# Operand splitting on the Pool engine in the banded attention phase, and how it is ordered with the Pool work that follows

A Trainium2 kernel in raw Bass, reviewed for correctness before it was run.

## The reference

~~~python
import math
import jax, jax.numpy as jnp
from jax import lax
import numpy as np
D_MODEL = 1024
BATCH = 1
SEQ = 1024
DEPTH = 2
DEC_BATCH = 1
DEC_SEQ = 32
PAST_LEN = 2048
CHUNK = 64
EPS = 1e-6
DH = 64
H_A = D_MODEL // (2 * DH)
A_W = H_A * DH
H_I = 8
D_I = 64
K_TOP = 256
QBLK = 64
N_BUCKETS = 32
T5_MAX_DIST = 1024
DK_B = 128
DV_B = 128
H_B = D_MODEL // (2 * DV_B)
B_KW = H_B * DK_B
B_VW = H_B * DV_B
H_C = D_MODEL // DH
C_W = H_C * DH
C_BACK = 8
C_WIN = C_BACK * CHUNK
REL_CLIP = 128
D_FF = ((-(-8 * D_MODEL // 3) + 255) // 256) * 256
N_EVEN = (DEPTH + 1) // 2
N_ODD = DEPTH // 2
EVEN_SIZES = (A_W, A_W, A_W, H_I * D_I, D_I, H_I, B_KW, B_KW, B_VW, B_VW)
EVEN_IN = sum(EVEN_SIZES)
kernel_name = "hybrid_streaming_dsa_hgrn2_chunkband"
F32 = jnp.float32
def _split(z, sizes):
    out, off = [], 0
    for s in sizes:
        out.append(z[..., off:off + s])
        off += s
    return out
def _rmsnorm(x, g):
    xf = x.astype(F32)
    y = xf * lax.rsqrt(jnp.mean(xf * xf, axis=-1, keepdims=True) + EPS)
    return (y * g.astype(F32)).astype(x.dtype)
def _adaln(c, w_ada, b_ada):
    mod = jnp.einsum('bd,de->be', jax.nn.silu(c), w_ada) + b_ada
    return jnp.split(mod, 6, axis=-1)
def _modulate(x, g, shift, scale):
    return _rmsnorm(x, g) * (1 + scale[:, None]) + shift[:, None]
def _swiglu(h, wg, wu, wd):
    a = jnp.einsum('btd,df->btf', h, wg)
    b = jnp.einsum('btd,df->btf', h, wu)
    return jnp.einsum('btf,fd->btd', jax.nn.silu(a) * b, wd)
def _t5_bucket(rel):
    nb = N_BUCKETS // 2
    max_exact = nb // 2
    base = jnp.where(rel > 0, nb, 0)
    n = jnp.abs(rel)
    large = max_exact + (jnp.log(jnp.maximum(n, 1).astype(F32) / max_exact)
                         / math.log(T5_MAX_DIST / max_exact) * (nb - max_exact)).astype(jnp.int32)
    large = jnp.minimum(large, nb - 1)
    return base + jnp.where(n < max_exact, n, large)
def _dsa_attend(q, qi, wi, k, v, ki, q_pos, k_pos, t5_table, k_sel):
    B, T = q.shape[:2]
    blk = min(QBLK, T)
    nb = T // blk
    def blocks(a):
        return jnp.moveaxis(a.reshape(B, nb, blk, *a.shape[2:]), 1, 0)
    k_chunk = k_pos // CHUNK
    def one_block(xs):
        qb, qib, wb, pb = xs
        s = jnp.einsum('bthd,bsd->bths', qib, ki).astype(F32) * (D_I ** -0.5)
        score = jnp.einsum('bth,bths->bts', wb.astype(F32) * (H_I ** -0.5), jax.nn.relu(s))
        q_chunk = pb // CHUNK
        adm = k_chunk[None, :] <= q_chunk[:, None]
        score = jnp.where(adm[None], score, -jnp.inf)
        _, idx = lax.top_k(score, k_sel)
        ks = jax.vmap(lambda kk, ii: kk[ii])(k, idx)
        vs = jax.vmap(lambda vv, ii: vv[ii])(v, idx)
        sel_pos = k_pos[idx]
        valid = (sel_pos // CHUNK) <= q_chunk[None, :, None]
        bias = t5_table[_t5_bucket(sel_pos - pb[None, :, None])]
        logits = (jnp.einsum('bthd,btkhd->bhtk', qb, ks).astype(F32) * (DH ** -0.5)
                  + jnp.moveaxis(bias, -1, 1).astype(F32))
        logits = jnp.where(valid[:, None], logits, -jnp.inf)
        p = jax.nn.softmax(logits, axis=-1)
        return jnp.einsum('bhtk,btkhd->bthd', p.astype(vs.dtype), vs)
    out = lax.map(one_block, (blocks(q), blocks(qi), blocks(wi), q_pos.reshape(nb, blk)))
    return jnp.moveaxis(out, 0, 1).reshape(B, T, H_A, DH)
def _hgrn2_chunk(S0, xs):
    q, k, v, g = xs
    T = q.shape[1]
    G = jnp.cumsum(g, axis=1)
    causal = jnp.tril(jnp.ones((T, T), dtype=bool))[None, :, :, None, None]
    decay = jnp.exp(jnp.where(causal, G[:, :, None] - G[:, None, :], -jnp.inf))
    att = jnp.einsum('bthk,btshk,bshk->bhts', q, decay, k)
    o = (jnp.einsum('bhts,bshv->bthv', att, v)
         + jnp.einsum('bthk,bhkv->bthv', q * jnp.exp(G), S0))
    G_end = G[:, -1]
    S = (jnp.exp(G_end)[..., None] * S0
         + jnp.einsum('bshk,bshv->bhkv', k * jnp.exp(G_end[:, None] - G), v))
    return S, o
def _hgrn2_scan(S0, q, k, v, g):
    B, T = q.shape[:2]
    blk = min(CHUNK, T)
    n = T // blk
    def to_chunks(a):
        return jnp.moveaxis(a.reshape(B, n, blk, *a.shape[2:]), 1, 0)
    S, o = lax.scan(_hgrn2_chunk, S0, (to_chunks(q), to_chunks(k), to_chunks(v), to_chunks(g)))
    return S, jnp.moveaxis(o, 0, 1).reshape(B, T, H_B, DV_B)
def _even_mixer(h, k_past, v_past, ki_past, S0, q_pos, k_pos, k_sel,
                w_in, w_out, t5_table, lb, g_norm):
    B, T = h.shape[:2]
    z = jnp.einsum('btd,de->bte', h, w_in)
    qa, ka, va, qi, ki, wi, qb, fb, ib, gb = _split(z, EVEN_SIZES)
    qa = qa.reshape(B, T, H_A, DH)
    ka = ka.reshape(B, T, H_A, DH)
    va = va.reshape(B, T, H_A, DH)
    qi = qi.reshape(B, T, H_I, D_I)
    if k_past is None:
        k_all, v_all, ki_all = ka, va, ki
    else:
        k_all = jnp.concatenate([k_past.astype(ka.dtype), ka], axis=1)
        v_all = jnp.concatenate([v_past.astype(va.dtype), va], axis=1)
        ki_all = jnp.concatenate([ki_past.astype(ki.dtype), ki], axis=1)
    oa = _dsa_attend(qa, qi, wi, k_all, v_all, ki_all, q_pos, k_pos, t5_table, k_sel)
    qh = jax.nn.silu(qb.astype(F32)).reshape(B, T, H_B, DK_B)
    f = lb + (1.0 - lb) * jax.nn.sigmoid(fb.astype(F32))
    kh = (1.0 - f).reshape(B, T, H_B, DK_B)
    gh = jnp.log(f).reshape(B, T, H_B, DK_B)
    vh = ib.astype(F32).reshape(B, T, H_B, DV_B)
    S, ob = _hgrn2_scan(S0.astype(F32), qh, kh, vh, gh)
    ob = ob * lax.rsqrt(jnp.mean(ob * ob, axis=-1, keepdims=True) + EPS)
    ob = ob.reshape(B, T, B_VW) * g_norm.astype(F32) * jax.nn.silu(gb.astype(F32))
    mix = jnp.concatenate([oa.reshape(B, T, A_W), ob.astype(oa.dtype)], axis=-1)
    return jnp.einsum('bte,ed->btd', mix, w_out), ka, va, ki, S
def _band_attend(q, k, v, q_pos, k_pos, rel_table):
    rel = jnp.clip(q_pos[:, None] - k_pos[None, :], -REL_CLIP, REL_CLIP) + REL_CLIP
    bias = jnp.moveaxis(rel_table[rel], -1, 0).astype(F32)
    logits = jnp.einsum('bthd,bshd->bhts', q, k).astype(F32) * (DH ** -0.5) + bias[None]
    logits = jnp.where((k_pos >= 0)[None, None, None, :], logits, -jnp.inf)
    p = jax.nn.softmax(logits, axis=-1)
    return jnp.einsum('bhts,bshd->bthd', p.astype(v.dtype), v)
def _chunk_band_prompt(q, k, v, rel_table):
    B, T = q.shape[:2]
    n = T // CHUNK
    pad = ((0, 0), (C_WIN, 0), (0, 0), (0, 0))
    kp = jnp.pad(k, pad)
    vp = jnp.pad(v, pad)
    qc = jnp.moveaxis(q.reshape(B, n, CHUNK, H_C, DH), 1, 0)
    def one_chunk(xs):
        qn, ci = xs
        start = ci * CHUNK
        kb = lax.dynamic_slice_in_dim(kp, start, C_WIN + CHUNK, axis=1)
        vb = lax.dynamic_slice_in_dim(vp, start, C_WIN + CHUNK, axis=1)
        q_pos = start + jnp.arange(CHUNK)
        k_pos = start - C_WIN + jnp.arange(C_WIN + CHUNK)
        return _band_attend(qn, kb, vb, q_pos, k_pos, rel_table)
    out = lax.map(one_chunk, (qc, jnp.arange(n)))
    return jnp.moveaxis(out, 0, 1).reshape(B, T, H_C, DH)
def _odd_project(h, w_in):
    B, T = h.shape[:2]
    z = jnp.einsum('btd,de->bte', h, w_in)
    q, k, v = _split(z, (C_W, C_W, C_W))
    return q.reshape(B, T, H_C, DH), k.reshape(B, T, H_C, DH), v.reshape(B, T, H_C, DH)
def setup_inputs(seed: int = 0) -> dict:
    key = jax.random.key(seed)
    ks = jax.random.split(key, 26)
    def nrm(k, shape, s):
        return jax.random.normal(k, shape, F32) * s
    c_buf = min(C_WIN, PAST_LEN)
    return {
        "x_prompt": nrm(ks[0], (BATCH, SEQ, D_MODEL), 1.0),
        "x_sample": nrm(ks[1], (DEC_BATCH, DEC_SEQ, D_MODEL), 1.0),
        "c_prompt": nrm(ks[2], (BATCH, D_MODEL), 1.0),
        "c_sample": nrm(ks[3], (DEC_BATCH, D_MODEL), 1.0),
        "cache_a_k": nrm(ks[4], (N_EVEN, DEC_BATCH, PAST_LEN, H_A, DH), 1.0),
        "cache_a_v": nrm(ks[5], (N_EVEN, DEC_BATCH, PAST_LEN, H_A, DH), 1.0),
        "cache_a_kidx": nrm(ks[6], (N_EVEN, DEC_BATCH, PAST_LEN, D_I), 1.0),
        "state_b": nrm(ks[7], (N_EVEN, DEC_BATCH, H_B, DK_B, DV_B), 0.5),
        "cache_c_k": nrm(ks[8], (N_ODD, DEC_BATCH, c_buf, H_C, DH), 1.0),
        "cache_c_v": nrm(ks[9], (N_ODD, DEC_BATCH, c_buf, H_C, DH), 1.0),
        "w_ada": nrm(ks[10], (DEPTH, D_MODEL, 6 * D_MODEL), 0.3 * D_MODEL ** -0.5),
        "b_ada": nrm(ks[11], (DEPTH, 6 * D_MODEL), 0.02),
        "norm_mix": 1.0 + nrm(ks[12], (DEPTH, D_MODEL), 0.05),
        "norm_ffn": 1.0 + nrm(ks[13], (DEPTH, D_MODEL), 0.05),
        "norm_final": 1.0 + nrm(ks[14], (D_MODEL,), 0.05),
        "w_in_even": nrm(ks[15], (N_EVEN, D_MODEL, EVEN_IN), D_MODEL ** -0.5),
        "w_out_even": nrm(ks[16], (N_EVEN, A_W + B_VW, D_MODEL), (A_W + B_VW) ** -0.5),
        "t5_table": nrm(ks[17], (N_BUCKETS, H_A), 0.5),
        "lb_logits": nrm(ks[18], (N_EVEN + 1, B_KW), 0.5),
        "norm_b_out": 1.0 + nrm(ks[19], (N_EVEN, B_VW), 0.05),
        "w_in_odd": nrm(ks[20], (N_ODD, D_MODEL, 3 * C_W), D_MODEL ** -0.5),
        "w_out_odd": nrm(ks[21], (N_ODD, C_W, D_MODEL), C_W ** -0.5),
        "rel_table_c": nrm(ks[22], (N_ODD, 2 * REL_CLIP + 1, H_C), 0.5),
        "w_ffn_gate": nrm(ks[23], (DEPTH, D_MODEL, D_FF), D_MODEL ** -0.5),
        "w_ffn_up": nrm(ks[24], (DEPTH, D_MODEL, D_FF), D_MODEL ** -0.5),
        "w_ffn_down": nrm(ks[25], (DEPTH, D_FF, D_MODEL), D_FF ** -0.5),
    }
def reference(x_prompt, x_sample, c_prompt, c_sample, cache_a_k, cache_a_v, cache_a_kidx, state_b,
              cache_c_k, cache_c_v, w_ada, b_ada, norm_mix, norm_ffn, norm_final, w_in_even, w_out_even,
              t5_table, lb_logits, norm_b_out, w_in_odd, w_out_odd, rel_table_c,
              w_ffn_gate, w_ffn_up, w_ffn_down):
    Bp, T = x_prompt.shape[:2]
    Bs, Ts = x_sample.shape[:2]
    P = cache_a_k.shape[2]
    c_buf = cache_c_k.shape[2]
    lb_all = jnp.cumsum(jax.nn.softmax(lb_logits.astype(F32), axis=0), axis=0)
    pos_p = jnp.arange(T)
    pos_s = P + jnp.arange(Ts)
    kpos_s = jnp.arange(P + Ts)
    cpos_s = jnp.concatenate([P - c_buf + jnp.arange(c_buf), pos_s])
    ksel_p = min(K_TOP, T // 4)
    ksel_s = min(K_TOP, (P + Ts) // 4)
    c_keep = min(C_WIN, T)
    xp, xs = x_prompt, x_sample
    akp, avp, aip, bsp, ckp, cvp = [], [], [], [], [], []
    aks, avs, ais, bss, cks, cvs = [], [], [], [], [], []
    for l in range(DEPTH):
        sh1p, sc1p, g1p, sh2p, sc2p, g2p = _adaln(c_prompt, w_ada[l], b_ada[l])
        sh1s, sc1s, g1s, sh2s, sc2s, g2s = _adaln(c_sample, w_ada[l], b_ada[l])
        hp = _modulate(xp, norm_mix[l], sh1p, sc1p)
        hs = _modulate(xs, norm_mix[l], sh1s, sc1s)
        if l % 2 == 0:
            e = l // 2
            lb = lb_all[e]
            mp, ka, va, ki, S = _even_mixer(hp, None, None, None, jnp.zeros((Bp, H_B, DK_B, DV_B), F32),
                                            pos_p, pos_p, ksel_p, w_in_even[e], w_out_even[e],
                                            t5_table, lb, norm_b_out[e])
            akp.append(ka); avp.append(va); aip.append(ki); bsp.append(S)
            ms, ka, va, ki, S = _even_mixer(hs, cache_a_k[e], cache_a_v[e], cache_a_kidx[e], state_b[e],
                                            pos_s, kpos_s, ksel_s, w_in_even[e], w_out_even[e],
                                            t5_table, lb, norm_b_out[e])
            aks.append(ka); avs.append(va); ais.append(ki); bss.append(S)
        else:
            o = l // 2
            q, k, v = _odd_project(hp, w_in_odd[o])
            op = _chunk_band_prompt(q, k, v, rel_table_c[o])
            mp = jnp.einsum('bte,ed->btd', op.reshape(Bp, T, C_W), w_out_odd[o])
            ckp.append(k[:, T - c_keep:]); cvp.append(v[:, T - c_keep:])
            q, k, v = _odd_project(hs, w_in_odd[o])
            k_all = jnp.concatenate([cache_c_k[o].astype(k.dtype), k], axis=1)
            v_all = jnp.concatenate([cache_c_v[o].astype(v.dtype), v], axis=1)
            osm = _band_attend(q, k_all, v_all, pos_s, cpos_s, rel_table_c[o])
            ms = jnp.einsum('bte,ed->btd', osm.reshape(Bs, Ts, C_W), w_out_odd[o])
            cks.append(k); cvs.append(v)
        xp = xp + g1p[:, None] * mp
        xs = xs + g1s[:, None] * ms
        hp = _modulate(xp, norm_ffn[l], sh2p, sc2p)
        hs = _modulate(xs, norm_ffn[l], sh2s, sc2s)
        xp = xp + g2p[:, None] * _swiglu(hp, w_ffn_gate[l], w_ffn_up[l], w_ffn_down[l])
        xs = xs + g2s[:, None] * _swiglu(hs, w_ffn_gate[l], w_ffn_up[l], w_ffn_down[l])
    y_prompt = _rmsnorm(xp, norm_final)
    y_sample = _rmsnorm(xs, norm_final)
    a_k_p = jnp.stack(akp); a_v_p = jnp.stack(avp); a_kidx_p = jnp.stack(aip); b_state_p = jnp.stack(bsp)
    c_k_p = jnp.stack(ckp); c_v_p = jnp.stack(cvp)
    a_k_s = jnp.stack(aks); a_v_s = jnp.stack(avs); a_kidx_s = jnp.stack(ais); b_state_s = jnp.stack(bss)
    c_k_s = jnp.stack(cks); c_v_s = jnp.stack(cvs)
    return (y_prompt, y_sample, a_k_p, a_v_p, a_kidx_p, b_state_p, c_k_p, c_v_p,
            a_k_s, a_v_s, a_kidx_s, b_state_s, c_k_s, c_v_s)
_drawn_inputs = setup_inputs
def setup_inputs(seed=0):
    import zlib
    import numpy as np
    out = dict(_drawn_inputs(seed))
    spreads = {}
    factors = {'cache_a_k': 5.438,
     'cache_a_v': 4.295,
     'cache_a_kidx': 4.522,
     'cache_c_k': 5.286,
     'cache_c_v': 4.239,
     'norm_ffn': 4.753,
     't5_table': 8.0,
     'norm_b_out': 8.0,
     'rel_table_c': 7.034}
    for name, (base, spread) in spreads.items():
        noise = np.random.default_rng([zlib.crc32(name.encode()), seed]).standard_normal(out[name].shape)
        drawn = base * np.exp(spread * noise) if base else spread * noise
        out[name] = __import__('jax').numpy.asarray(drawn.astype(out[name].dtype))
    for name, factor in factors.items():
        out[name] = (out[name] * factor).astype(out[name].dtype)
    return out
~~~

## The kernel before

This version failed with a data race:

~~~text
RaceCondition: Serialization hazard (Pool instruction with Q7 core 4 writing SBUF partitions 64-79 then Pool instruction with Q7 core 0 writing SBUF partitions 64-79): the earlier instruction is Pool instruction #808 and engine Pool is only synchronized with Pool instructions through #807 when the current instruction issues; two Q7 cores both reading, or both writing, the same 16 SBUF partitions at the same time can corrupt data and hang the Pool engine (seen on trn2 hardware). Make the Pool engine wait for the earlier instruction's completion before it issues the current one.
Earlier instruction:
I-25496 :  PL TensorTensor wait:S[pc_split_hi]>=1 out=[dt.float32r@pc_q_lo1_25337_set:[[1024, 128], [1, 512]]] in=[dt.float32@pc_q1_set:[[1024, 128], [1, 512]], dt.float32@pc_q_hi1_set:[[1024, 128], [1, 512]]] op=AluOpType.subtract  update:S[pc_split_lo]++1
Current instruction:
I-25500 :  PL Memset out=[dt.float32@pc_bias1_set+81920:[[1280, 64], [640, 2], [1, 64]]] mode=Const constant=4048155338  update:S[pc_band]++1
~~~

Parts that the change does not touch are left out, as marked.

~~~python
import math
from contextlib import ExitStack
import numpy as np
import concourse.bass as bass
from concourse import mybir
F32 = mybir.dt.float32
I32 = mybir.dt.int32
I16 = mybir.dt.int16
BF16 = mybir.dt.bfloat16
F32R = mybir.dt.float32r
ACT = mybir.ActivationFunctionType
ALU = mybir.AluOpType
AX_X = mybir.AxisListType.X
P = 128
D = 1024
KD = D // P
T = 1024
S = 32
N = T + S
PAST = 2048
EPS = 1e-6
DH = 64
HA = 8
HC = 16
HB = 4
KTOP = 256
FF = 2816
KF = FF // P
CHUNK = 64
BACK = 8 * CHUNK
TILES = T // P
THIRD = N // 3
THIRDS = [(t * THIRD, (t + 1) * THIRD) for t in range(3)]
SPANS = [(0, THIRD, 0), (THIRD, 2 * THIRD, 0), (2 * THIRD, T, 0), (T, N, 1)]
MASKED = -1e30
OUT_OF_REACH = -3.0e38
SIGN = -2 ** 31
# ... lines 38 to 41 left out
BAND_KEYS = BACK + P
REL = 128
BAND_LEN = 768
SKEW_A, SKEW_C, SKEW_S = T + P - 1, BAND_KEYS + P - 1, PAST + S + S - 1
class Tools:
    def __init__(self, nc):
        self.nc, self.stack, self.sems = nc, ExitStack(), []
    def sb(self, name, shape, dt=F32):
        return self.stack.enter_context(self.nc.sbuf_tensor(name, shape, dt))
    def ps(self, name, shape, dt=F32):
        return self.stack.enter_context(self.nc.psum_tensor(name, shape, dt))
    def sem(self, name):
        self.sems.append(self.nc.alloc_semaphore(name))
# ... lines 55 to 84 left out
ADA_GROUP = 4
ADA_GROUPS = 2 * 6 * KD // ADA_GROUP
ADA_FIRST = 2 * KD // ADA_GROUP
TRUNK_PARTS = [4, 4, 3, 4, 4, 3]
assert sum(TRUNK_PARTS) == KF
PART_FIRST = [sum(TRUNK_PARTS[:p]) for p in range(len(TRUNK_PARTS))]
PART_MAX = max(TRUNK_PARTS)
SEVENTHS = (1, 3, 4)
PLAIN_PARTS = [p for p in range(len(TRUNK_PARTS)) if p not in SEVENTHS]
PLAIN_FIRST = {p: sum(TRUNK_PARTS[q] for q in PLAIN_PARTS if q < p) for p in PLAIN_PARTS}
THIRD_SPANS = [SPANS[0:1], SPANS[1:2], SPANS[2:4]]
TOK_WIDE = 256
TOK_TILES = [(lo, min(lo + P, N)) for lo in range(0, N, P)]
TOK_SAMPLES = len(TOK_TILES) - 1
TOK_ORDER = [TOK_SAMPLES] + list(range(TOK_SAMPLES))
BLOCK, HALF, KH = N // 4, N // 2, KD // 2
BLOCK_SPANS = [[(BLOCK * b, BLOCK * b + BLOCK, 0)] for b in range(3)] + [[(3 * BLOCK, T, 0), (T, N, 1)]]
HALF_SPANS = [[(0, HALF, 0)], [(HALF, T, 0), (T, N, 1)]]
UP_FIRST, DOWN_FIRST = KD // 2, KD // 2 + KF
M1, M2, M3, M4, M5, M6, M7, B12 = range(1, 9)
UP_ORDER = [M1, M2, M6, M5, M7, M3, M4]
DOWN_ORDER = [M1, M5, M6, M3, M2, M7, M4]
DOWN_PAIRS = [(M1, M2), (M5, M6), (M3,), (M7, M4)]
DOWN_PLACE = {product: (n, i) for n, own in enumerate(DOWN_PAIRS) for i, product in enumerate(own)}
DOWN_LAST = [M2, M6, M3, M4]
LEFT = HALF - (N - T)
LEFT_TOKENS, LEFT_SAMPLES = LEFT // 2, (N - T) // 2
EIGHTH = 2 * HALF
QUADS = {M1: 0, M2: 1, B12: 2, M3: 3, M6: 4, M5: 5, M7: 6, M4: 7}
SEVEN = UP_FIRST + 2
RING, RING_WIDE = 6, 8
PAIR_PLACE, WIDE_PLACE = 6, 8
SCALES = {(1, 2): [(0, 0), (1, 0)], (1, 3): [(2, 0), (3, 0)], (2, 0): [(4, 0), (5, 0)], (2, 1): [(6, 0), (7, 0)],
          (2, 2): [(0, 1), (1, 1), (2, 1)]}
TOKEN_PIECES = [0, P, THIRD - P]
# ... lines 120 to 237 left out
QUAD = 4 * KH * HALF
AHEAD = 6
# ... lines 240 to 279 left out
def trunk_phase(nc, io, l, x, c, places, early, mix_stored, next_pair=None, samples_stored=None, stored=None):
# ... lines 281 to 287 left out
    with Tools(nc) as m:
# ... lines 289 to 291 left out
        SUM_AT, KEPT_AT = places.sums - base, places.kept - base
# ... lines 293 to 1566 left out
SAMPLE_KEYS = PAST + S
SAMPLE_AT = score_offset(TILES)
def choosing(m, score, mask_sample_dram, room, regrouped):
    rows = [(P, score_offset(i), P * (i + 1)) for i in range(2, TILES)] + [(S, SAMPLE_AT, SAMPLE_KEYS)]
    R = len(rows)
# ... lines 1572 to 1645 left out
FRONT_TOKENS = 2 * P
FRONT_CHUNKS = [KI] + list(range(QI, QI + 4)) + list(range(QB, QB + 8)) + list(range(KA, KA + 4)) + \
    list(range(QA, QA + 4)) + list(range(GB, GB + 4))
ADA_REST = range(ADA_FIRST, ADA_GROUPS)
# ... lines 1650 to 2260 left out
def attention_phase(nc, name, io, z, q0, k0, vt, v0, skew, width, heads, back, mask, side, ident, mix, first, s_stored, last_stored,
# ... lines 2262 to 2265 left out
    U = len(units)
    G = heads // 4
# ... lines 2268 to 2325 left out
        plain_turns += n not in late_no
        turn_place.append(place)
        turn_before.append(held.get(place))
        held[place] = n
    act_no = [sum(by_act[:n]) for n in range(len(by_act) + 1)]
    last_turn = [turn_no[s, turns_of(s) - 1] for s in range(last_of)]
    with Tools(nc) as m:
        places = [(first.at, first.end)]
        if out_at is not None:
            places.append((out_at, out_at + 8 * T))
        def sb(tile, shape, dt=F32):
            for n, (at, end) in enumerate(sorted(places)):
                if nc.sbuf_base <= at < nc.sbuf_base + 4 * math.prod(shape[1:]):
                    m.sb(f"{name}_kept_free{n}", [P, (end - nc.sbuf_base) // 4])
            homes_of[tile] = nc.sbuf_base
            return m.sb(tile, shape, dt)
        homes_of = {}
        q, k = [first.q, sb(f"{name}_q1", [P, T])], [first.k, sb(f"{name}_k1", [P, T])]
        raw_homes = [homes_of[f"{name}_{x}1"] for x in "qk"]
        if joined:
            q_hi, k_hi = ([sb(f"{name}_{x}_hi{b}", [P, T], F32R) for b in range(2)] for x in "qk")
            homes = [(first.at + 8 * width, first.at + 8 * width + 4 * T), raw_homes]
            q_lo, k_lo = ([nc.alloc_sbuf_tensor_at(f"{name}_{x}_lo{b}", [P, T], F32R, offset=homes[b][n]) for b in range(2)]
                          for n, x in enumerate("qk"))
        v = [sb(f"{name}_v{b}", [P, TILES, P]) for b in range(2)]
        bias = [first.bias, sb(f"{name}_bias1", [P, 2, width])]
        extra_all = sb(f"{name}_extra", [P, 4, T]) if mask is not None else None
        extra = [extra_all[:, a, :] for a in range(4)] if mask is not None else None
        prob_all = sb(f"{name}_prob", [P, 2 * depth * max(keys)])
        prob = [prob_all[:, max(keys) * a:max(keys) * a + max(keys)] for a in range(2 * depth)]
        spread = [sb(f"{name}_spread{b}", [P, 4 * P]) for b in range(2)] if mask is not None else None
        probT = [sb(f"{name}_probT{a}", [P, 2 * max(keys)]) for a in range(2)]
        least, total, inv = (sb(f"{name}_{x}", [P, 2 * U]) for x in ("least", "sum", "inv"))
        if out_at is None:
            oT = [sb(f"{name}_oT{b}", [P, T]) for b in range(2)]
        else:
            oT = [nc.alloc_sbuf_tensor_at(f"{name}_oT{b}", [P, T], F32, offset=out_at + 4 * T * b) for b in range(2)]
        dots = [m.ps(f"{name}_dots{a}", [P, 1024]) for a in range(2)]
        turn = [m.ps(f"{name}_turn{b}", [P, 512]) for b in range(2)]
        out = [m.ps(f"{name}_out{b}", [P, 512]) for b in range(2)]
        s_q = sb(f"{name}_s_q", [P, G, 4, S])
        s_k_new, s_v_new = sb(f"{name}_s_k_new", [P, 2 * G, S]), sb(f"{name}_s_v_new", [S, 256 * G])
        own_sides = 1
        s_k = [sb(f"{name}_s_k{g}", [P, 2, side.past]) for g in range(own_sides)]
        s_v = [sb(f"{name}_s_v{g}", [P, side.blocks, 256]) for g in range(own_sides)]
        s_bias = [sb(f"{name}_s_bias{g}", [P, side.keys]) for g in range(G)]
        s_mask = sb(f"{name}_s_prob", [P, side.keys]) if mask is not None else None
        s_tail = sb(f"{name}_s_tail", [S, P])
        s_least, s_total, s_inv = sb(f"{name}_s_least", [P, G, 4]), sb(f"{name}_s_sum", [P, G]), sb(f"{name}_s_inv", [P, G])
        s_o = [sb(f"{name}_s_o{b}", [P, DH]) for b in range(2)]
        s_oT = [sb(f"{name}_s_oT{b}", [DH, P]) for b in range(2)]
        s_small_in = m.sem(f"{name}_s_small_in")
        s_k_in, s_v_in, s_bias_in = ([m.sem(f"{name}_s_{x}{g}") for g in range(G)] for x in ("k_in", "v_in", "bias_in"))
        s_mask_in, s_zero, s_masked = m.sem(f"{name}_s_mask_in"), m.sem(f"{name}_s_zero"), m.sem(f"{name}_s_masked")
        s_top, s_prob_ready, s_inv_ready = (m.sem(f"{name}_s_{x}") for x in ("top", "prob", "inv"))
        qk_in, bias_in, v_in, stored = ([m.sem(f"{name}_{x}{b}") for b in range(2)] for x in ("qk_in", "bias_in", "v_in", "stored"))
        head = early(m, io) if early else None
        ahead = next_weights(m) if next_weights else None
        band_masked, extra_ready, dots_done, logits = (m.sem(f"{name}_{x}") for x in ("band", "extra", "dots", "logits"))
        prob_ready, turned, act_copied, dve_copied = (m.sem(f"{name}_{x}") for x in ("prob", "turned", "act_copied", "dve_copied"))
        split_hi, split_lo = m.sem(f"{name}_split_hi"), m.sem(f"{name}_split_lo")
        inv_ready, out_done, finished, weighed = (m.sem(f"{name}_{x}") for x in ("inv", "out", "finished", "weighed"))
        block = m.block()
        def wait_copies(eng, n):
            if act_no[n]:
                eng.wait_ge(act_copied, act_no[n])
            if n - act_no[n]:
                eng.wait_ge(dve_copied, n - act_no[n])
        def z_landed(eng):
            for r in range(3):
                eng.wait_ge(z_stored[r], 16 * ((z_stores - r + 2) // 3))
        def turn_at(n):
            return out[0][:, 0:2 * P] if turn_place[n] == 2 else turn[turn_place[n]]
        def turn_free(eng, n):
            if turn_before[n] is not None:
                wait_copies(eng, turn_before[n] + 1)
        def values_done(eng, s):
            if tile(s) is not None:
                eng.wait_ge(out_done, tile(s) + 1)
            elif group(s) is not None:
                eng.wait_ge(turned, value_no[group(s)] + 1)
        def logits_of(u, hd):
            return sums_before[step_of["tile", u]] + hd + 1
        def prob_of(s, hd):
            return prob[2 * (s % depth) + hd]
        def side_prob(g):
            return s_mask[:] if mask is not None else prob_of(step_of["side", g], 0)[:, 0:side.keys]
        def group_columns(u, j):
            return slice(512 * j, min(512 * j + 512, 2 * keys[units[u][1]]))
        @block.sync
        def _(sp):
            def loads(g):
                b = g % 2
                if g >= 2:
                    sp.wait_ge(dots_done, dots_after[step_of["tile", TILES * (g - 1) - 1]])
                if g:
                    sp.dma_start(q[b][:], z[q0 + g][:, 0:T]).then_inc(qk_in[b], 16)
                    sp.dma_start(k[b][:], z[k0 + g][:, 0:T]).then_inc(qk_in[b], 16)
                if g >= 2:
                    sp.wait_ge(logits, logits_of(TILES * (g - 1) - 1, 1))
                if g:
                    sp.dma_start(bias[b][:], shifted(skew[2 * g:2 * g + 2], P, width + P - 1, P - 1, width)).then_inc(bias_in[b], 16)
                if g >= 2:
                    sp.wait_ge(out_done, TILES * (g - 1))
                sp.dma_start(v[b][:], vt[0:T, v0 + P * g:v0 + P * g + P].rearrange("(i p) n -> p i n", p=P)
                             ).then_inc(v_in[b], 16)
            def side_loads(g):
                own = g % own_sides
                if g >= own_sides:
                    sp.wait_ge(dots_done, dots_after[step_of["side", g - own_sides]])
                sp.dma_start(s_k[own][:], side.k_past[2 * g:2 * g + 2].rearrange("c p n -> p c n")).then_inc(s_k_in[g], 16)
                if g >= own_sides:
                    sp.wait_ge(turned, value_no[g - own_sides] + 1)
                sp.dma_start(s_v[own][:], side.v_past[:, 256 * g:256 * g + 256].rearrange("(i p) n -> p i n", p=P)
                             ).then_inc(s_v_in[g], 16)
            def side_small_loads():
                for hd in range(2):
                    half = slice(DH * hd, DH * hd + DH)
                    sp.dma_start(s_q[half, :, hd::2, :].rearrange("p g c n -> p (g c) n"),
                                 z[q0:q0 + 2 * G, half, T:N].rearrange("c p n -> p c n")).then_inc(s_small_in, 16)
                sp.dma_start(s_k_new[:], z[k0:k0 + 2 * G, :, T:N].rearrange("c p n -> p c n")).then_inc(s_small_in, 16)
                sp.dma_start(s_v_new[:], vt[T:N, v0:v0 + 256 * G]).then_inc(s_small_in, 16)
                if side.mask_dram is not None:
                    for j in range(4):
                        sp.dma_start(s_mask[S * j:S * j + S, :], side.mask_dram).then_inc(s_mask_in, 16)
                for g in range(G):
                    for j in range(4):
                        sp.dma_start(s_bias[g][S * j:S * j + S, :],
                                     shifted(side.skew[4 * g + j:4 * g + j + 1], S, side.length, side.shift, side.keys)
                                     .rearrange("p h n -> p (h n)")).then_inc(s_bias_in[g], 16)
            z_landed(sp)
            loads(0)
            loads(1)
            side_small_loads()
            for g in range(own_sides):
                side_loads(g)
            if head:
                head.loads(sp)
            for g in range(pairs):
                if g + 2 < pairs:
                    loads(g + 2)
                if ahead and g == 0:
                    ahead.loads(sp)
                if g == pairs - 1 and head:
                    sp.wait_ge(extra_ready, 2 * U)
                    head.query_load(sp)
                if g < pairs - 1:
                    sp.wait_ge(finished, 2 * (g + 1))
                    sp.dma_start(mix[g][:, 0:T], oT[g % 2][:]).then_inc(stored[g % 2], 16)
                for late in range(own_sides, G):
                    if side.after[late - own_sides] // TILES == g:
                        side_loads(late)
            for half in range(2):
                sp.wait_ge(finished, 2 * pairs - 1 + half)
                own = slice(T // 2 * half, T // 2 * half + T // 2)
                sp.dma_start(mix[pairs - 1][:, own], oT[1][:, own]).then_inc(last_stored if half else stored[1], 16)
                if half == 0:
                    for b in range(2):
                        sp.wait_ge(stored[b], 16 * (pairs // 2))
                    if ahead:
                        ahead.mix_load(sp)
            if ahead:
                ahead.mix_done(sp)
            if head:
                head.loads_done(sp)
        @block.gpsimd
        def _(pool):
            for hd in range(2):
                pool.memset(s_q[DH * (1 - hd):DH * (2 - hd), :, hd::2, :], 0.0).then_inc(s_zero, 1)
                pool.wait_ge(s_zero, hd + 1)
            def side_mask(piece):
                g, part = divmod(piece, 4)
                own = slice(side.keys // 4 * part, side.keys // 4 * (part + 1))
                if part == 0:
                    pool.wait_ge(s_mask_in, 64)
                    pool.wait_ge(s_bias_in[g], 64)
                pool.tensor_tensor(s_bias[g][:, own], s_bias[g][:, own], s_mask[:, own], ALU.add).then_inc(s_masked, 1)
            def mask_band(g):
                b = g % 2
                if g:
                    pool.wait_ge(bias_in[b], 16 * ((g + 1) // 2))
                pool.memset(bias[b][0:CHUNK, :, width - CHUNK:width], MASKED).then_inc(band_masked, 1)
                pool.memset(bias[b][CHUNK:P, :, 0:CHUNK], MASKED).then_inc(band_masked, 1)
                pool.wait_ge(band_masked, 2 * g + 2)
            def weigh(u):
                n, s = keys[units[u][1]], step_of["tile", u]
                pool.wait_ge(inv_ready, u + 1)
                for hd in range(2):
                    own = prob_of(s, hd)[:, 0:n]
                    pool.tensor_scalar(own, own, inv[:, 2 * u + hd:2 * u + hd + 1], 1.0, ALU.mult, ALU.mult).then_inc(weighed, 1)
            def split(g, n):
                b, at = g % 2, slice(T // 2 * (n // 2), T // 2 * (n // 2) + T // 2)
                raw, hi, lo = ((q, q_hi, q_lo), (k, k_hi, k_lo))[n % 2]
                if n == 0:
                    pool.wait_ge(qk_in[b], 32 * ((g + 1) // 2))
                    if g >= 3:
                        pool.wait_ge(dots_done, dots_after[step_of["tile", TILES * (g - 1) - 1]])
                pool.tensor_copy(hi[b][:, at], raw[b][:, at]).then_inc(split_hi, 1)
                pool.wait_ge(split_hi, 4 * (g - 1) + n + 1)
                pool.tensor_tensor(lo[b][:, at], raw[b][:, at], hi[b][:, at].bitcast(F32), ALU.subtract).then_inc(split_lo, 1)
            if mask is None:
                mask_band(0)
                for u, (g, i) in enumerate(units):
                    weigh(u)
                    if 3 <= i < 7 and g < pairs - 1:
                        pool.wait_ge(weighed, 2 * u + 2)
                        split(g + 1, i - 3)
                    if i == 3 and g < pairs - 1:
                        pool.wait_ge(weighed, 2 * u + 2)
                        mask_band(g + 1)
                    if ahead and i == 0 and pairs - AHEAD <= g:
                        ahead.split(pool, g - pairs + AHEAD)
            else:
                for u, (g, i) in enumerate(units):
                    b = g % 2
                    if i == 0 and g:
                        pool.wait_ge(bias_in[b], 16 * ((g + 1) // 2))
                    for hd in range(2):
                        if u >= 2:
                            pool.wait_ge(logits, logits_of(u - 2, hd))
                        pool.tensor_tensor(extra[2 * (u % 2) + hd][:, 0:keys[i]], bias[b][:, hd, width - keys[i]:width],
                                           mask[:, score_offset(i):score_offset(i + 1)], ALU.add).then_inc(extra_ready, 1)
                    if g == 1:
                        side_mask(i)
            if ahead:
                ahead.done(pool)
        def at_dots(s):
            return 512 * (s % 2) if not wide(s) else 0
        def dots_free(pe, s):
            if s and (wide(s) or wide(s - 1)):
                pe.wait_ge(logits, sums_before[s])
            elif s >= 2:
                pe.wait_ge(logits, sums_before[s - 1])
        def in_halves(s):
            return joined and units[tile(s)][0] > 0 and keys[units[tile(s)][1]] == 640
        def halves(ap, n):
            return ap.rearrange("p (b n) -> p b n", n=n)[:, :, 0:320]
        @block.tensor
        def _(pe):
            def split_scores(s):
                u = tile(s)
                g, i = units[u]
                b, n = g % 2, keys[i]
                first = P * (i + 1) - n
                wide_by = 320 if in_halves(s) else max(n, 256)
                for piece in range(2 if in_halves(s) else 1):
                    for p, (left, right) in enumerate(((q_hi, k_hi), (q_hi, k_lo), (q_lo, k_hi))):
                        for hd in range(2):
                            half = slice(DH * hd, DH * hd + DH)
                            at = at_dots(s) + 512 * piece
                            last = pe.matmul(dots[hd][:, at:at + wide_by], left[b][half, P * i:P * i + P],
                                             right[b][half, first + wide_by * piece:first + wide_by * piece + wide_by],
                                             start=p == 0, stop=p == 2)
                last.then_inc(dots_done, 1)
            def scores(s):
                u = tile(s)
                g, i = units[u]
                b, n = g % 2, keys[i]
                if i == 0 and g:
                    if joined:
                        pe.wait_ge(split_lo, 4 * g)
                    else:
                        pe.wait_ge(qk_in[b], 32 * ((g + 1) // 2))
                dots_free(pe, s)
                if joined and g:
                    split_scores(s)
                    return
                first = P * (i + 1) - n
                for lo in range(0, n, 512):
                    hi = min(lo + 512, n)
                    for hd in range(2):
                        half = slice(DH * hd, DH * hd + DH)
                        last = pe.matmul(dots[hd][:, at_dots(s) + lo:at_dots(s) + hi], q[b][half, P * i:P * i + P],
                                         k[b][half, first + lo:first + hi], start=True, stop=True)
                last.then_inc(dots_done, 1)
            def turns(s, j):
                if group(s) is not None:
                    side_turns(s, j)
                    return
                u = tile(s)
                g, i = units[u]
                n = turn_no[s, j]
                cols = group_columns(u, j)
                pe.wait_ge(prob_ready if mask is not None else weighed, 2 * u + (1 if cols.stop <= keys[i] else 2))
                turn_free(pe, n)
                if turn_place[n] == 2 and i == 4:
                    pe.wait_ge(finished, u // 4)
                for c in range(cols.start, cols.stop, P):
                    hd, own = divmod(c, keys[i])
                    last = pe.transpose(turn_at(n)[:, c - cols.start:c - cols.start + P], prob_of(s, hd)[:, own:own + P], ident[:])
                last.then_inc(turned, 1)
            def values(s):
                u = tile(s)
                g, i = units[u]
                b = g % 2
                if i == 0:
                    pe.wait_ge(v_in[b], 16 * (g // 2 + 1))
                wait_copies(pe, last_turn[s] + 1)
                if u >= 8 and u % 4 == 0:
                    pe.wait_ge(finished, u // 4 - 1)
                at, bank = P * (u % 4), out[u // 4 % 2]
                for c in range(blocks[u]):
                    for hd in range(2):
                        last = pe.matmul(bank[DH * hd:DH * hd + DH, at:at + P], v[b][:, i + 1 - blocks[u] + c, DH * hd:DH * hd + DH],
                                         probT[s % 2][:, keys[i] * hd + P * c:keys[i] * hd + P * c + P],
                                         start=c == 0, stop=c == blocks[u] - 1)
                last.then_inc(out_done, 1)
            def spread_inverse(quad):
                n = spread_no[quad]
                turn_free(pe, n)
                pe.wait_ge(inv_ready, 4 * quad + 4)
                for j in range(4):
                    for hd in range(2):
                        col = 2 * (4 * quad + j) + hd
                        last = pe.matmul(turn_at(n)[DH * hd:DH * hd + DH, P * j:P * j + P],
                                         inv[:, col:col + 1].to_broadcast([P, DH]), ident[:], start=True, stop=True)
                last.then_inc(turned, 1)
            def side_scores(s):
                g = group(s)
                if g == 0:
                    pe.wait_ge(s_zero, 2)
                    pe.wait_ge(s_small_in, 64)
                pe.wait_ge(s_k_in[g], 16)
                dots_free(pe, s)
                for p, (lo, hi) in enumerate(side.pieces):
                    for c in range(lo, hi, 512):
                        e = min(c + 512, hi)
                        for j in range(4):
                            own = s_k[g % own_sides][:, j // 2, c:e] if c < side.past else s_k_new[:, 2 * g + j // 2, :]
                            last = pe.matmul(dots[p][S * j:S * j + S, c - lo:e - lo], s_q[:, g, j, :], own, start=True, stop=True)
                    last.then_inc(dots_done, 1)
                if side.tail:
                    n = tail_no[g]
                    turn_free(pe, n)
                    for j in range(4):
                        last = pe.matmul(turn_at(n)[S * j:S * j + S, 0:S], s_q[:, g, j, :], s_k_new[:, 2 * g + j // 2, :],
                                         start=True, stop=True)
                    last.then_inc(turned, 1)
            def side_turns(s, j):
                g, n = group(s), turn_no[s, j]
                lo, hi = quads[j]
                pe.wait_ge(s_prob_ready, g + 1)
                turn_free(pe, n)
                for c in range(lo, hi):
                    rows = P if c < side.blocks else S
                    last = pe.transpose(turn_at(n)[0:rows, P * (c - lo):P * (c - lo) + P],
                                        side_prob(g)[:, P * c:P * c + rows], ident[:])
                last.then_inc(turned, 1)
            def side_values(s):
                g = group(s)
                n = value_no[g]
                pe.wait_ge(s_v_in[g], 16)
                wait_copies(pe, max(turn_before[n], last_turn[s]) + 1)
                for c in range(side.blocks + 1):
                    for j in range(4):
                        of_head = slice(DH * j, DH * j + DH)
                        if c < side.blocks:
                            left = probT[s % 2][:, P * c + S * j:P * c + S * j + S]
                            right = s_v[g % own_sides][:, c, of_head]
                        else:
                            left = s_tail[:, S * j:S * j + S]
                            right = s_v_new[:, 256 * g + DH * j:256 * g + DH * j + DH]
                        last = pe.matmul(turn_at(n)[S * j:S * j + S, 0:DH], left, right, start=c == 0, stop=c == side.blocks)
                last.then_inc(turned, 1)
            def side_turn_out(g):
                n = side_out_no[g]
                wait_copies(pe, max(turn_before[n], value_no[g]) + 1)
                pe.transpose(turn_at(n)[0:DH, 0:P], s_o[g % 2][:], ident[:]).then_inc(turned, 1)
            for s in range(last_of + 5):
                if tile(s) is not None:
                    scores(s)
                elif group(s) is not None:
                    side_scores(s)
                for j in late_turns(s - 3) if joined else ():
                    turns(s - 3, j)
                for j in range(min(turns_of(s - 2), 2)):
                    turns(s - 2, j)
                if tile(s - 3) is not None:
                    values(s - 3)
                elif group(s - 3) is not None:
                    side_values(s - 3)
                if mask is not None and ends_quad(s - 3):
                    spread_inverse(tile(s - 3) // 4)
                for j in () if joined else late_turns(s - 2):
                    turns(s - 2, j)
                if group(s - 4) is not None:
                    side_turn_out(group(s - 4))
        @block.vector
        def _(dve):
            def logit(s, hd):
                u = tile(s)
                g, i = units[u]
                n, b = keys[i], g % 2
                dve.wait_ge(dots_done, dots_after[s])
                if mask is not None:
                    dve.wait_ge(extra_ready, 2 * u + hd + 1)
                    add = extra[2 * (u % 2) + hd][:, 0:n]
                else:
                    dve.wait_ge(band_masked, 2 * g + 2)
                    add = bias[b][:, hd, width - n:width]
                if s >= depth:
# ... lines 2727 to 2925 left out
LEVELS = 7
SMALL = 5
ROUNDS = 3
ROUND = 3 * P
# ... lines 2930 to 3026 left out
def recurrence(nc, io, c, head, mix, next_weights, samples_stored, tiles_stored, tail_stored):
    SLOTS = SMALL + 3
    STEPS = LEVELS + 1
    LAST = 2 * LEVELS + 2
    with Tools(nc) as m:
# ... lines 3032 to 3081 left out
        SWAPPED = TILES - 1
# ... lines 3083 to 3498 left out
def build_program(nc, io):
    def dram(name, shape):
        io[name] = nc.dram_tensor(f"scratch_{name}", shape, F32, kind="Internal").ap()
# ... lines 3502 to 3601 left out
_OUTS = [("z0", (Z0_CHUNKS, P, N)), ("zt0", (N, 1024 + HA)), ("z1", (Z1_CHUNKS, P, N)), ("zt1", (N, 1024)),
         ("state_p", (HB, P, P)), ("state_s", (HB, P, P)), ("yT", (P, KD, N))]
def kernel(**inputs):
# ... lines 3605 to 3608 left out
    for name, a in arrays_of(inputs).items():
        arrays[f"in_{name}_dram"] = a = np.ascontiguousarray(a)
        io[name] = nc.dram_tensor(f"in_{name}_dram", a.shape, mybir.dt.from_np(a.dtype), kind="ExternalInput").ap()
    for name, shape in _OUTS:
        io[name] = nc.dram_tensor(f"out_{name}_dram", shape, F32, kind="ExternalOutput").ap()
# ... lines 3614 to 3631 left out
~~~

## The change

In the banded attention, every head pair after the first has its q and k rewritten by the Pool engine as a rounded float32r part and a float32r remainder, so the scores can be built from three float32r products instead of fp32 matmuls. The splitting is spread over tiles 3 to 6 of the previous pair, next to the probability weighing and the band masking. This version makes Pool wait for each remainder subtraction to complete before it issues its next instruction. The following band memset, which starts at partition 64 and so divides partitions among the Q7 cores differently, is then ordered behind the subtraction.

~~~diff
--- before.py
+++ after.py
@@ -2522,8 +2522,9 @@
                         pool.wait_ge(dots_done, dots_after[step_of["tile", TILES * (g - 1) - 1]])
                 pool.tensor_copy(hi[b][:, at], raw[b][:, at]).then_inc(split_hi, 1)
                 pool.wait_ge(split_hi, 4 * (g - 1) + n + 1)
                 pool.tensor_tensor(lo[b][:, at], raw[b][:, at], hi[b][:, at].bitcast(F32), ALU.subtract).then_inc(split_lo, 1)
+                pool.wait_ge(split_lo, 4 * (g - 1) + n + 1)
             if mask is None:
                 mask_band(0)
                 for u, (g, i) in enumerate(units):
                     weigh(u)
~~~

## The check

The check is the build for the chip, then a run in the instruction-level simulator with its race detector on. The run must end, and the outputs must be finite and agree with the reference within bounds. The ways it can end:

A. it passes
B. a data race: two accesses to the same memory (SBUF, PSUM or DRAM) that nothing orders, a PSUM bank conflict among them
C. a semaphore race: a wait that different increments can meet, or an increment or clear that is not ordered with a wait and can change what the wait sees
D. deadlock or hang: instructions wait on each other for ever, whether the build finds the cycle, the simulator stops, or the run times out
E. NaN or inf turns up in an output or on the way
F. wrong values: finite, but they differ from the reference by more than the check allows
G. a read of memory that was never written or still holds another tile's data, or an access out of bounds
H. the build refuses the kernel: no space, an operand or instruction that the hardware rules do not allow, or a check of the builder such as low-precision accumulation
I. the chip stops the program with an error

## The review, before the run

**The reported hazard.** At i == 3 Pool runs `weigh`, `split(g + 1, 0)` and `mask_band(g + 1)`. The subtract covers 128 partitions, so core 4 writes 64-79. The second memset, `bias[b][CHUNK:P, :, 0:CHUNK]`, starts at partition 64, so core 0 writes 64-79 (offset 81920 / 1280 = 64). The Trainium skill's GPSIMD Engine Reference says consecutive Pool instructions are no barrier between the cores. The old code waited on `split_hi`, which reaches only the copy (#807). The new wait reaches #808.

**Count of the new wait.** `split` runs in the order g = 1..7, n = 0..3, with one `split_lo` increment per call. After call (g, n) the total is 4(g-1)+n+1, exactly the awaited value, and 28 at the end. Pool is the only incrementer and waits on an instruction it has already issued. This adds no cycle and no ambiguous wait.

**Other neighbouring Pool instructions.**
- The first band memset (0-63) and the second (64-127) use the same cores on disjoint partitions. `wait_ge(band_masked, 2 * g + 2)` closes both before the next `weigh`.
- `weigh` to `split` is closed by `wait_ge(weighed, 2 * u + 2)`, and copy to subtract by `split_hi`.
- The opening `s_q` memsets each wait on `s_zero`.
- `ahead.split` follows `weigh` at i == 0. Its body is not shown, but that adjacency is unchanged.

**Split buffers.**
- `lo[1]` lies over raw q1/k1. SP reloads them for g = 3 only after `dots_done` of tile 15. PE issued those matmuls after `split_lo >= 4 * g`, so Pool's reads and writes are ordered first.
- `hi[1]` is rewritten at g = 3 behind the `g >= 3` wait, also tile 15. `hi[0]` is first written for g = 2, after `qk_in[0] >= 32`.
- `lo[0]` is placed at `first.at + 8 * width`. The bias takes 2·640·4 = 5120 = 8·width bytes, so this is right if `first` holds bias, q, k in that order. The layout is not shown.

**PSUM.** Tile 0 computes 256 columns for 128 keys, inside bank `512 * (s % 2)` and from fully split k. The 640-key tiles write 0:320 and 512:832, matching `halves`. The two heads use different `dots` tensors. Each bank has one open group, started at p == 0. `dots_free` waits for all earlier logits around wide steps.

**Deadlock.** PE's scores for (g, 0) wait for the split at (g-1, 6), which needs `inv_ready` of that tile. If no side step intervenes, that tile is two steps back. This is safe if DVE produces the inverse one step behind its logits. It would hang if DVE took logits of step s before the inverse of step s-2. The DVE loop is hidden. However, `turns(s - 2)` needs that weighing immediately after `scores(s)`, which suits a one-step lag. SP's loads for pair g+1 wait only on pair g-1, so the Pool waits at tile 3 can be met.

**Numerics.** hi·hi + hi·lo + lo·hi drops only lo·lo. The subtraction uses the stored rounded `hi`, so the remainder is consistent.

**Build.** The previous version built and ran into this phase. One more semaphore wait changes no operand and no space.

**Least trust.** Everything from pair 1 onward deserves the least trust. The earlier run stopped during pair 0, so the float32r scores, the hidden DVE reads through `halves` and the `lo[0]` placement had not been exercised in that run. The visible parts are consistent.

A 0.64, B 0.13, C 0.02, D 0.07, E 0.02, F 0.07, G 0.03, H 0.01, I 0.01

Forecast: A.

## The result

The version passed the check. It also gave the right result on a Trainium2 chip.

## Why

The version that failed and the one that passed differ by one line, so that line decides the reported race. Everything else below is explained by the code. No run with another part left out is shown.

**Subtract against band memset.** The message names the trip: its subtract waits for `S[pc_split_hi]>=1`, which is `4 * (g - 1) + n + 1` at g = 1, n = 0. That call comes from `split(g + 1, i - 3)` at g = 0, i = 3. The same trip then calls `mask_band(1)`. The subtract covers 128 partitions, and core 4 has 64-79. The second memset starts at 81920 / 1280 = partition 64, and the message gives 64-79 there to core 0.

In the old code the wait between the two calls was `pool.wait_ge(weighed, 2 * u + 2)`, which covers the weighing only. The last wait on the split itself was on `split_hi`, which covers the copy. That matches "only synchronized with Pool instructions through #807". The new line `pool.wait_ge(split_lo, 4 * (g - 1) + n + 1)` asks for 1 on this trip, and only the subtract just issued can supply it.

**The value of the wait.** Each call increments `split_lo` once, and calls run g = 1, 2, … with n = 0 to 3, so the total after a call equals the awaited value. A value one lower would already be met and would leave #808 uncovered. Waiting for `4 * g` after n = 0 would stop Pool: increments two to four come from later Pool instructions that stand behind the wait. Neither was run.

**The other side of the memset.** The next `weigh` writes all 128 partitions from partition 0, so the core assignment changes back. `pool.wait_ge(band_masked, 2 * g + 2)` closes that. The first memset covers partitions 0-63 from partition 0, so its cores match the subtract's there. That fits the message naming the second memset.

**In-place remainder.** For odd pairs `lo[1]` lies at `raw_homes`, over the raw q and k. The copy to `hi` must finish reading first, and `pool.wait_ge(split_hi, ...)` orders that. SP reloads the raw buffer only after `dots_done` of the last tile that used it. Those matmuls stand behind `pe.wait_ge(split_lo, 4 * g)`. The value `4 * g` covers both halves of q and of k for that pair. A smaller value was not run.

**No hang.** In the PE's program order the scores of tile (g, 0) come after those of (g-1, 6). They wait for the split that Pool does at (g-1, 6), behind `inv_ready` for that tile. Whichever engine raises `inv_ready` must therefore do so before it blocks on the later scores. The code that raises it is left out. The run ended, so the order holds.

**Numbers.** Of the four products of the stored parts, the three used leave out only lo·lo, and the remainder is taken against the stored `hi`. The outputs were within bounds. How much margin remains is not shown.

The pass does not isolate any of the older waits. It also does not show the layout behind `first.at + 8 * width`. It shows only that these gave no race and no wrong value.

## On a chip

The version gave the right result on a Trainium2 chip, but one right run cannot by itself exclude a Pool overlap that depends on timing; the ordering argument rests on the wait in the code and the detector's silence. The tool message says that such overlaps can corrupt data and hang the Pool engine, as seen on trn2 hardware. Whether the earlier version would have failed on a chip was not run.

## The review in hindsight

The forecast was right. The deciding step was the count: "After call (g, n) the total is 4(g-1)+n+1, exactly the awaited value". Together with "The old code waited on `split_hi`, which reaches only the copy (#807)", it shows that the wait covers precisely the instruction the message named and cannot block on anything later.

The review also looked for the same hazard elsewhere instead of stopping at the reported pair. It closed the change back from the band memset to the next `weigh` with the wait on `band_masked`. It saw that the earlier run had stopped in pair 0, so the pass had to cover float32r scores which that run had not reached. It left the DVE order and the `lo[0]` placement open as not shown, and the run showed no fault from either.

One small gap: it passed over the `wait_ge(weighed, 2 * u + 2)` that stands directly before `mask_band`. That line looks like a guard for the memset and covers only the weighing, which explains why the old code could seem ordered.

## What to carry to other kernels

The Trainium skill's GPSIMD Engine Reference says that consecutive Pool instructions are no barrier between the cores. Check that a wait standing between them reaches the first of the two and not only an instruction before it, and that its value needs no increment from Pool instructions that stand behind the wait. Then look for the same change of cores on the way back.
